# A change to a kernel

A Trainium2 kernel in Tile. Each change is traced through the code before it is run; then its result is given, and at the end why.

## The inputs

From the reference program:

~~~python
D_MODEL = 1024
BATCH = 1
SEQ = 512
DEPTH = 2
N_EVEN = (DEPTH + 1) // 2
N_ODD = DEPTH // 2
M_WIDTH = D_MODEL // 2
M_HEADS = 4
M_HEAD_DIM = M_WIDTH // M_HEADS
M_CONV = 4
QKV_BLOCK = 4
M_CHUNK = 64
S_WIDTH = D_MODEL // 2
S_GROUP = 16
S_GROUPS = S_WIDTH // S_GROUP
S_STATE = 64
DT_MIN = 1e-3
DT_MAX = 1e-1
IN_EVEN = 2 * M_WIDTH + S_WIDTH
MIX_EVEN = M_WIDTH + S_WIDTH
H_EXPAND = 128
H_HEADS = D_MODEL // H_EXPAND
H_WIDTH = H_HEADS * H_EXPAND
H_CHUNK = 64
IN_ODD = 4 * H_WIDTH
D_FF = -(-8 * D_MODEL // (3 * 256)) * 256
EPS = 1e-6
kernel_name = 'hybrid_mlstm_s5_hgrn2_trunk'
~~~

The reference program's inputs, by name, type and shape:

~~~text
x: float32 [1, 512, 1024]
norm_g: float32 [2, 4, 1024]
ab_w_in: float32 [1, 1024, 1536]
ab_conv_w: float32 [1, 4, 512]
ab_conv_b: float32 [1, 512]
ab_wq: float32 [1, 128, 4, 4]
ab_wk: float32 [1, 128, 4, 4]
ab_wv: float32 [1, 128, 4, 4]
ab_w_if: float32 [1, 1536, 8]
ab_b_if: float32 [1, 8]
ab_mh_gain: float32 [1, 512]
ab_skip: float32 [1, 512]
ab_a_re: float32 [1, 32, 64]
ab_a_im: float32 [1, 32, 64]
ab_log_dt: float32 [1, 32]
ab_b_re: float32 [1, 32, 64, 16]
ab_b_im: float32 [1, 32, 64, 16]
ab_c_re: float32 [1, 32, 16, 64]
ab_c_im: float32 [1, 32, 16, 64]
ab_d: float32 [1, 512]
ab_w_glu: float32 [1, 512, 512]
ab_b_glu: float32 [1, 512]
ab_w_out: float32 [1, 1024, 1024]
c_w_in: float32 [1, 1024, 4096]
c_lb_raw: float32 [2, 1024]
c_g_gain: float32 [1, 1024]
c_w_out: float32 [1, 1024, 1024]
ffn_w1: float32 [2, 1024, 2816]
ffn_w3: float32 [2, 1024, 2816]
ffn_w2: float32 [2, 2816, 1024]
~~~

## The kernel

This version passes the check below. Parts that the changes do not touch are left out, as marked.

~~~python
from contextlib import ExitStack
import numpy as np
import concourse.bacc as bacc
import concourse.bass as bass
import concourse.tile as tile
from concourse import mybir
from concourse.bass_utils import run_bass_kernel_spmd
F32 = mybir.dt.float32
F32R = mybir.dt.float32r
BF16 = mybir.dt.bfloat16
AF = mybir.ActivationFunctionType
ALU = mybir.AluOpType
PSUM = bass.MemoryType.PSUM
T = 512
D = 1024
KD = 8
# ... lines 17 to 28 left out
BANKS = {"mm": 4, "s": 2, "m": 2}
def table(**k):
    r, o = {}, 0
    for n, w in k.items():
        r[n] = (o, w)
        o += w
# ... lines 35 to 41 stand in the diff
        self.fr = dict(pe=0.0, v=0.0, a=0.0, g=0.0, d=0.0)
        self.tasks = []
        self.ev = {}
        self.n = 0
        self.table = None
        self.w = 0.0
        self.alone = False
    def spawn(self, gen, wake=0.0, prio=1):
        self.n += 1
        self.tasks.append([wake, prio, self.n, gen, None, None, 0.0])
    SLACK = 1.8
    def on(self, eng, t=0.0):
        return ["v" if eng == "tt" and self.alone else eng.replace("tt", "g"), t]
    def signal(self, key, t):
        self.ev[key] = t
    def run(self):
        while self.tasks:
            now = self.fr["pe"]
# ... lines 60 to 91 left out
    def _go(self, eng, after, cost):
        s = max(self.fr[eng], after, self.w)
        if eng == "v" and cost < 0.15 and after == 0.0:
            cost += 0.06
        self.fr[eng] = s + cost
        self.done = s + cost + self.LAT[eng]
        return self.done
# ... lines 99 to 102 left out
            n *= s
        return n
    def mm(self, out, lhsT, rhs, start=True, stop=True, after=0.0, beside=False):
# ... lines 106 to 112 stand in the diff
    def act(self, out, in_, func=AF.Copy, scale=1.0, bias=0.0, after=0.0):
        x = (0 if isinstance(scale, float) else 0.093) + (0 if isinstance(bias, float) else 0.093)
        t = self.SETS.get(func, self.table)
        if t != self.table:
            self.table = t
            self.nc.scalar.preload_act_table_set(t)
            self.fr["a"] = max(self.fr["a"], self.w) + 1.29
        self.nc.scalar.activation(out=out, in_=in_, func=func, scale=scale, bias=bias)
        return self._go("a", after, self._n(out) / 1200.0 + 0.08 + x)
    def tt(self, out, in0, in1, op, after=0.0, eng="v"):
        n = self._n(out)
        if eng == "v" or self.alone and op != ALU.pow:
            self.nc.vector.tensor_tensor(out=out, in0=in0, in1=in1, op=op)
            return self._go("v", after, n / 960.0 + 0.07)
        self.nc.gpsimd.tensor_tensor(out=out, in0=in0, in1=in1, op=op)
        return self._go("g", after, n * (0.00176 if op == ALU.mult and len(in0.shape) > 2 else 0.0022) + (0.2 + 0.17 * n if op == ALU.pow else 0.1))
    def ts(self, out, in0, s1, op0, s2=None, op1=ALU.bypass, after=0.0, eng="v"):
        n = self._n(out)
        e = self.nc.vector if eng == "v" else self.nc.gpsimd
        e.tensor_scalar(out=out, in0=in0, scalar1=s1, scalar2=s2, op0=op0, op1=op1)
        return self._go(eng, after, n / 1530.0 + (0.065 if isinstance(s1, float) else 0.12) if eng == "v" else n * 0.00096 + 0.1)
    def stt(self, out, in0, scalar, in1, op0, op1, after=0.0):
        self.nc.vector.scalar_tensor_tensor(out=out, in0=in0, scalar=scalar, in1=in1, op0=op0, op1=op1)
        return self._go("v", after, self._n(out) / 960.0 + 0.13)
    def scan(self, out, d0, d1, op0, op1, after=0.0):
        self.nc.vector.tensor_tensor_scan(out, d0, d1, 0.0, op0, op1)
        return self._go("v", after, self._n(out) / 480.0 + 0.07)
    def zero(self, out, value=0.0):
        self.nc.gpsimd.memset(out, value)
        return self._go("g", 0.0, self._n(out) * 0.0009 + 0.05)
    def dma(self, out, in_, after=0.0, mb=0.0):
# ... lines 144 to 146 left out
class Weights:
# ... lines 148 to 151 left out
        self.S, self.pool, self.chunks = S, pool, chunks
# ... lines 153 to 155 left out
    def load(self, i, after=0.0):
# ... lines 157 to 161 left out
        ts = []
# ... lines 163 to 168 left out
    def task(self):
        S = self.S
        ring = []
        for i in range(len(self.chunks)):
# ... lines 173 to 191 left out
            r, n, ts = self.raw.pop(i)
# ... lines 193 to 213 left out
class Kernel:
    def __init__(self, ctx, tc, a, out):
        self.ctx, self.tc, self.nc, self.a, self.out = ctx, tc, tc.nc, a, out
        self.S = Sched(tc.nc)
        self.cst = ctx.enter_context(tc.tile_pool(name="cst", bufs=1))
        self.per = ctx.enter_context(tc.tile_pool(name="per", bufs=1))
        self.wp = ctx.enter_context(tc.tile_pool(name="wp", bufs=1))
        self.ps = ctx.enter_context(tc.tile_pool(name="ps", bufs=4, space=PSUM))
        self.nbank = dict.fromkeys(BANKS, 0)
        self.X = self.per.tile([128, KD, 516], F32, name="X")
# ... lines 224 to 238 left out
    def alloc(self, tag):
        return (yield from self.allocs(tag, 1))[0]
    def allocs(self, tag, count):
        n0 = self.nbank[tag]
        self.nbank[tag] += count
        r = []
        for n in range(n0, n0 + count):
            if n >= BANKS[tag]:
                yield ("free", tag, n - BANKS[tag])
            r.append((self.ps.tile([128, 512], F32, name=f"b{tag}{n}", tag=tag, bufs=BANKS[tag]), ("free", tag, n)))
        return r
    def free(self, key):
        self.S.signal(key, self.S.done)
# ... lines 252 to 260 left out
    def pt(self, tag, shape=(128, 512), dt=F32, bufs=1):
        return self.per.tile(list(shape), dt, name=tag, tag=tag, bufs=bufs)
    def consts(self):
        S, nc, c = self.S, self.nc, self.cst
        p1 = c.tile([128, P1["n"]], F32, name="p1")
        p2 = c.tile([128, P2["n"]], F32, name="p2")
# ... lines 267 to 270 left out
        self.p2 = lambda n: get(p2, P2, n)
        self.ng = self.p1("ng").rearrange("p (l i k) -> p l i k", l=2, i=4)
        self.sel = self.p1("sel")
        self.ident, self.tri = self.p2("ident"), self.p2("tri")
# ... lines 275 to 296 left out
        S.spawn(late(), prio=0)
        S.nc.scalar.preload_act_table_set(S.SETS[AF.Sin])
        S.table = S.SETS[AF.Sin]
        self.mean = c.tile([128, 1], F32, name="mean")
        self.one = c.tile([128, 1], F32, name="one")
# ... lines 302 to 304 left out
        ps = self.ps.tile([128, 512], F32, name="warm", tag="m", bufs=BANKS["m"])
# ... lines 306 to 310 left out
    def rstd_cols(self, accs, nt, after=0.0):
        S = self.S
# ... lines 313 to 329 left out
    def rstd_rows(self, q, nt, tag, strided=False, after=0.0):
        S = self.S
        yield "p2"
        yield after
        ps, key = yield from self.alloc("m")
# ... lines 335 to 347 left out
    def prod(self, ps, chunk, xh, xl, ks, cols, first=True, last=True, kofs=0):
        S = self.S
# ... lines 350 to 361 left out
        S = self.S
        i = self.W.take()
        yield ("w", i)
        ps, key = yield from self.alloc("mm")
# ... lines 366 to 374 left out
        S.spawn(self.evac(evac(ps, slice(0, T), t), key), wake=t, prio=1.3)
    def start4(self, evacs, ready):
        S = self.S
# ... lines 378 to 382 left out
        for hf in range(2):
# ... lines 384 to 397 left out
    def out_phase(self, xh, xl, nk, src, dst, gi=None, nxt=None, need=None, k0=0):
        S = self.S
# ... lines 400 to 412 left out
        def ev(ps, cols, t, m):
# ... lines 414 to 416 left out
            hf = cols.start // 256
# ... lines 418 to 427 left out
            elif not alone:
                sq = self.pt(f"n{2 + m % 2}")
                t = S.act(sq[:, cols], self.y[m][:, cols], AF.Square, after=t)
                t = S.tt(acc[:, cols], acc[:, cols], sq[:, cols], ALU.add, after=t, eng="v" if m >= KD - 2 else "g")
            else:
                sq = self.rj if m == KD - 1 else self.pt("n4")
# ... lines 434 to 445 left out
        ids = [self.W.take() for _ in range(m0, KD)]
        for hf in range(2):
            cols = slice(256 * hf, 256 * hf + 256)
            for j, i in enumerate(ids):
                yield ("w", i)
                ps, key = yield from self.alloc("mm")
                for t in self.prod(ps[:, 0:256], i, xh, xl, range(k0, k0 + nk), cols, kofs=k0):
                    yield 0
                S.spawn(self.evac(ev(ps[:, 0:256], cols, t, m0 + j), key), wake=t)
                if hf == 1:
                    self.W.release(i)
    def junction(self, accs, cols, gi, nxt):
        S = self.S
        hf = cols.start // 256
        l, i = gi
        q, t = yield from self.rstd_cols([a[:, cols] for a in accs], 2, after=S.cur[0])
        rb, t = yield from self.rstd_rows(q, 2, self.rj[:, cols] if nxt or not hf else None, after=t)
        if nxt and hf == 0:
# ... lines 464 to 470 stand in the diff
            yield from self.finish(rb, cols, t)
            S.signal(("half", gi), t)
            return
        tk, low = [0.0] * KD, [None] * KD
        for k in range(KD + 2):
            yield t
            if k < KD:
                if hf == 0:
# ... lines 479 to 481 left out
                tk[k] = S.stt(tmp, self.y[k][:, cols], self.ng[:, l, i, k:k + 1], rb, ALU.mult, ALU.mult, after=t)
            if 0 < k <= KD:
                j = k - 1
                xk = self.x[j][:, cols]
                tmp = self.jt[j % 4 // 2][:, 256 * (j % 2):256 * (j % 2) + 256]
                tk[j] = S.tt(xk, xk, tmp, ALU.add, after=tk[j])
                low[j] = self.operand(j, cols, nxt, tk[j])
            if k > 1:
# ... lines 490 to 497 stand in the diff
            tk = []
            for j in (k, k + 1):
                yield t
                xk, tmp = self.x[j][:, cols], self.fin[j][:, cols]
                tk.append((xk, tmp, S.tt(tmp, self.y[j][:, cols], rb, ALU.mult, after=t)))
            for (xk, tmp, t1), eng in zip(tk, "gg" if k == 2 else "gv"):
                t1 = S.tt(xk, xk, tmp, ALU.add, after=t1, eng=eng)
            S.dma(self.out[:, k:k + 2, cols], self.X[:, k:k + 2, cols], after=max(S.fr["g"], t1), mb=0.26)
            t = max(t, S.fr["v"] - 0.6)
    def operand(self, k, cols, nxt, tk):
        S = self.S
        xk = self.x[k][:, cols]
# ... lines 510 to 528 stand in the diff
        self.xl = [None] * KD
        for k in range(KD):
            yield ("x", k)
            g = self.ng[:, nxt[0], nxt[1], k:k + 1]
            h = self.xh[k] = self.pt(f"xh{k}", dt=F32R)
            l = self.xl[k] = self.pt(f"xl{k}", dt=F32R)
            t = S.act(h, self.x[k], scale=g, after=self.tx[k])
            yield t
            t = S.stt(l, self.x[k], g, h.bitcast(F32), ALU.mult, ALU.subtract, after=t)
            S.signal((nxt, k, 1), t)
            S.spawn(self.square(k, nxt), prio=1.05)
    def square(self, k, nxt):
        S = self.S
        if k == 0:
            self.sums = yield from self.alloc("m")
        else:
            yield ("sq", k - 1)
        sq = self.Y[:, k]
# ... lines 547 to 554 left out
    def prenorm(self, nxt):
        S = self.S
        st = nxt == (0, 0)
        q, t = yield from self.rstd_cols(None if st else [self.acc2], 4, after=S.cur[0])
        self.rc = q
        S.signal(("rc", nxt), t)
        rb, t = yield from self.rstd_rows(q, 4, "n4", strided=st, after=t)
        self.rb = rb
        S.signal(("rb", nxt), t)
    def ffn(self, l, nxt):
        S = self.S
        me = (l, 2)
        with_pool = self.tc.tile_pool(name=f"ffn{l}", bufs=1)
        fp = with_pool.__enter__()
# ... lines 569 to 611 left out
    def lower_bound(self):
        S, c = self.S, self.cst
# ... lines 614 to 617 left out
        self.lb = c.tile([128, 8], F32, name="lb")
        self.oml = c.tile([128, 8], F32, name="oml")
        self.gg = self.p2("gg")
# ... lines 621 to 629 left out
    def mixer1(self, nxt):
        S = self.S
        me = (1, 0)
        pool = self.tc.tile_pool(name="mix1", bufs=1)
        fp = pool.__enter__()
# ... lines 635 to 702 left out
        def gates():
            for h in range(8):
# ... lines 705 to 715 left out
                tk = S.ts(a, a, -1.0, ALU.mult, 1.0, ALU.add, after=t, eng="g")
# ... lines 717 to 743 left out
        def head(h, em, d, b, dec, t4, t6):
# ... lines 745 to 751 left out
            pk, keyk = yield from self.alloc("s")
            for i in range(4):
                c = slice(128 * i, 128 * i + 128)
                tk = S.tp(pk[:, c], em[:, c], self.ident)
# ... lines 756 to 763 left out
            tk = S.act(kst, pk, after=tk)
# ... lines 765 to 787 left out
            for i in range(4):
# ... lines 789 to 795 left out
                to = S.mm(o[64:128], b[:, 128 * i + 64:128 * i + 128], st[:, 2 * i], start=False, stop=True,
                          beside=True)
            yield S.on("a", to)
            sq = self.pt("n6")
# ... lines 800 to 822 left out
        S.spawn(gates(), prio=1)
        S.spawn(heads(), prio=1)
# ... lines 825 to 852 left out
        yield from self.out_phase(oh, ol, KD, None, None, (1, 1), nxt, need=[("out1", h) for h in range(8)])
        pool.__exit__(None, None, None)
    def angle(self, r, th, k):
        S = self.S
# ... lines 857 to 861 left out
    def sincos(self, sn, cs, r, k, outs=None):
        S = self.S
        S.ts(r, r, 6.28, ALU.min, -6.28, ALU.max)
        t = S.act(k, r, AF.Sin, scale=0.5, after=S.fr["v"])
        t = S.act(sn, r, AF.Sin, scale=0.25, after=t)
# ... lines 867 to 869 left out
        S.ts(sn, sn, 2.0, ALU.mult, 2.0, ALU.add)
        for so, co, e in outs or [(sn, cs, None)]:
            c = (slice(None),) * 2 + (e,) if outs else slice(None)
            S.ts(co, cs[c], 1.0, ALU.add)
            S.tt(so, sn[c], k[c], ALU.mult)
    def s5_setup(self, fp):
        S, nc = self.S, self.nc
        w = lambda n, sh: fp.tile(list(sh), F32, name=n)
        tmp = [fp.tile([128, 512], F32, name=f"set{i}", tag=f"t{i}") for i in (2, 3, 4)]
        par = self.p1("s5").rearrange("p (i g) -> p i g", i=3)
        bri = self.setb[:, 0:512].rearrange("p (r g e) -> p r g e", r=2, g=16)
# ... lines 881 to 890 stand in the diff
        dt, th, mag, r, k, sn, cs, ar, ai, x1, x2, gr, gi, rho = [sm[:, i, :] for i in range(14)]
        are, aim = par[:, 0], par[:, 1]
        nc.vector.memset(k, float(np.float32(np.e)))
        def exp(o, x):
            t = S.tt(o, k, x, ALU.pow, after=max(td, S.fr["v"]), eng="g")
            S.ts(x2, x, float(1.0 - np.float32(np.e) / np.e), ALU.mult, 1.0, ALU.add)
# ... lines 897 to 910 stand in the diff
        yield from exp(mag, x1)
        yield S.on("v")
# ... lines 913 to 923 left out
        S.ts(x1, ar, -1.0, ALU.add)
# ... lines 925 to 928 left out
        yield S.on("v")
        S.tt(gi, gi, x1, ALU.subtract)
# ... lines 931 to 937 stand in the diff
        self.angle(r, th, k)
        yield S.on("v")
        S.ts(k, r, 12288.0, ALU.add)
        S.ts(k, k, 12288.0, ALU.subtract)
        S.tt(x1, r, k, ALU.subtract)
        ei = self.sel[:, 32:56].unsqueeze(1).broadcast_to([128, 16, 24])
        b24 = lambda z: z.unsqueeze(2).broadcast_to([128, 16, 24])
        yield S.on("v")
        S.tt(q24, b24(k), ei, ALU.mult)
        S.ts(k24, q24, 1.0 / TWO_PI, ALU.mult, MAGIC, ALU.add)
        yield S.on("v")
        S.ts(k24, k24, MAGIC, ALU.subtract)
# ... lines 950 to 957 left out
        for z, e in ((self.ra, slice(0, 8)), (self.rbb, slice(8, 24))):
            S.ts(z, r24[:, :, e], PI, ALU.min, -PI, ALU.max)
# ... lines 960 to 965 stand in the diff
                          for i in range(4)]
        g1 = gr.unsqueeze(2).broadcast_to([128, 16, 16])
        g2 = gi.unsqueeze(2).broadcast_to([128, 16, 16])
        S.tt(A1, g1, bri[:, 0], ALU.mult)
        S.tt(B1, g2, bri[:, 1], ALU.mult)
        yield S.on("v")
# ... lines 972 to 979 stand in the diff
        for e in range(1, 4):
            p, q = pc[:, :, :, (e - 1) // 2], pc[:, :, :, e // 2]
# ... lines 982 to 986 left out
            S.tt(pc[:, 0, :, e], x1, x2, ALU.subtract)
            t = S.tt(pc[:, 1, :, e], cs, dt, ALU.add)
            S.act(pb[:, :, :, 3 - e], pc[:, :, :, e - 1], after=t)
        S.tt(rho, mag, mag, ALU.mult)
# ... lines 991 to 1102 stand in the diff
            yield ("u", s)
        self.yh, self.yl = [None] * 4, [None] * 4
        U = self.U = [self.X[:, 4 + j, 0:T] for j in range(4)]
        for j in range(4):
            u = self.X[:, j, 0:T]
            ps, key = yield from self.alloc("s")
            for p in range(4):
                c = slice(128 * p, 128 * p + 128)
                t = S.tp(ps[:, c], u[:, c], self.ident)
            yield t
            S.act(U[j], ps, after=t)
            self.free(key)
        S.signal("ud", S.fr["pe"])
        v3 = lambda x: x.rearrange("p (g c) -> p g c", g=4)
        for j in range(4):
            yield ("WB", j)
            yield ("cs", j)
            t1, t2, t3, t4 = [fp.tile([128, T], F32, name=f"t{i}", tag=f"t{i}") for i in range(1, 5)]
            co, si = self.cs[j]
            pv = yield from self.allocs("s", 2)
# ... lines 1123 to 1129 stand in the diff
            S.tt(t1, vr, co, ALU.mult, after=t)
            yield S.on("v")
            S.tt(t4, vr, si, ALU.mult)
            self.free(kr)
            yield S.on("v")
            S.tt(t3, vi, co, ALU.mult)
# ... lines 1136 to 1143 stand in the diff
                S.zero(v3(z)[:, :, 0:1])
            yield S.on("v")
            S.tt(t1, t1, t2, ALU.add)
            yield S.on("v")
            rho = lambda p: self.rho[:, 4 * j + p:4 * j + p + 1].broadcast_to([128, 128])
            for p in range(4):
                c = slice(128 * p, 128 * p + 128)
# ... lines 1151 to 1153 left out
            for p in range(4):
                c = slice(128 * p, 128 * p + 128)
# ... lines 1156 to 1170 left out
    def rotations(self, fp):
        S = self.S
        v4 = lambda x: x.rearrange("p (g a b) -> p g a b", g=4, a=8)
        yield ("rc", (0, 0))
        for j in range(4):
            cs = fp.tile([128, 2, T], F32, name="csq", tag="S6", bufs=2) if j < 2 else self.Y[:, 2 * j:2 * j + 2]
            k = fp.tile([128, T], F32, name="tp", tag="tp")
            co, si = cs[:, 0], cs[:, 1]
            g4 = slice(4 * j, 4 * j + 4)
            yield S.on("v")
            t = S.tt(v4(si), self.ra[:, g4].unsqueeze(3).broadcast_to([128, 4, 8, 16]),
                     self.rbb[:, g4].unsqueeze(2).broadcast_to([128, 4, 8, 16]), ALU.add)
            yield S.on("a", t)
            S.act(k, si, AF.Sin, scale=-0.5, after=t)
            t = S.act(co, si, AF.Sin, scale=0.25, after=t)
            yield S.on("a", t)
            t = S.act(si, co, AF.Square, scale=2.0)
            S.act(co, k, AF.Square)
            yield S.on("v", t)
            t = S.stt(si, si, 2.0, k, ALU.subtract, ALU.mult, after=t)
            yield S.on("a")
            t = max(t, S.act(co, co, AF.Identity, scale=-2.0, bias=self.one))
            self.cs[j] = co, si
            S.signal(("cs", j), t)
            yield t
    def s5_out(self, fp, j, xr, xi):
# ... lines 1197 to 1218 stand in the diff
        self.free(key)
        self.yh[j] = fp.tile([128, T], F32R, name=f"yh{j}", tag=f"S1{j}")
        self.yl[j] = fp.tile([128, T], F32R, name=f"yl{j}", tag=f"S2{j}")
        t1_ = S.act(self.yh[j], U[j], after=t)
        yield S.on("v", t1_)
        t = S.tt(self.yl[j], U[j], self.yh[j].bitcast(F32), ALU.subtract, after=t1_)
        S.signal(("yl", j), t)
    def ml_setup(self, fp):
        S, nc = self.S, self.nc
        wq = self.p2("wqkv").rearrange("p (i j e) -> p i j e", i=3, j=4)
        wt = self.p2("wqkt").rearrange("p (i j e) -> p i j e", i=2, j=4)
        self.cv = self.p2("conv").rearrange("p (j i) -> p j i", j=4)
        self.hv = self.p2("hv").rearrange("p (i j) -> p i j", i=3)
        self.bif = self.p2("bif")
        self.wg = self.tts[:, 1536:1792].rearrange("p (z j g) -> p z j g", z=2, j=4)
        self.negm = fp.tile([128, 128], BF16, name="negm")
        self.idb = fp.tile([128, 128], BF16, name="idb")
        yield ("rc", (0, 0))
# ... lines 1237 to 1266 left out
        ps, key = yield from self.alloc("m")
# ... lines 1268 to 1274 left out
    def conv(self, j, t):
        S = self.S
# ... lines 1277 to 1279 left out
        yield S.act(y, x, AF.Identity, scale=w(3), bias=w(4), after=t)
# ... lines 1281 to 1287 left out
    def mlstm(self, fp):
        S, nc = self.S, self.nc
# ... lines 1290 to 1328 left out
        S.spawn(values(), prio=0.8)
        S.spawn(queries(), prio=1.15)
# ... lines 1331 to 1353 left out
        S.act(b, lf, AF.Abs, after=t)
# ... lines 1355 to 1357 left out
        S.stt(lf, lf, 0.0, b, ALU.min, ALU.subtract, after=t)
# ... lines 1359 to 1379 left out
        one = lambda h: self.sel[:, 62 + h:63 + h].broadcast_to([128, 128])
        P = [None] * 4
        def head(h):
# ... lines 1383 to 1385 left out
            pd, kd = yield from self.alloc("mm")
# ... lines 1387 to 1393 left out
            self.free(kd)
            ps, key = yield from self.alloc("m")
# ... lines 1396 to 1399 left out
            self.free(key)
            S.signal(("P", h), t)
        S.spawn(head(0), prio=1.2)
        S.spawn(head(1), prio=1.2)
        yield t
        ps, key = yield from self.alloc("m")
        for i in range(4):
# ... lines 1407 to 1413 stand in the diff
        tg = S.act(gate, ps[:, 0:384].rearrange("p (i z h) -> p i z h", i=4, z=3)[:, :, :, 0:4], after=t)
        tg = S.act(sold_, ps[:, 384:400], after=t)
        self.free(key)
        sold = lambda h, c: sold_[:, 4 * h + c:4 * h + c + 1]
        kw = []
        for i in range(4):
            if i == 2:
                for h in (2, 3):
                    yield ("P", h - 2)
                    S.spawn(head(h), prio=1.2)
            ps, key = yield from self.alloc("m")
            for h in range(4):
                t = S.tp(ps[:, tok[h]], xc[:, h, tok[i]], self.ident)
            yield S.on("v", max(t, tg))
            k_ = self.pt(f"xh{4 + i}")
            kw.append(k_)
            S.tt(k_.rearrange("p (h e) -> p h e", h=4), ps.rearrange("p (h e) -> p h e", h=4),
                 gate[:, i, 0].unsqueeze(2).broadcast_to([128, 4, 128]), ALU.mult, after=max(t, tg))
# ... lines 1432 to 1438 left out
        for i in range(4):
# ... lines 1440 to 1442 left out
            nxt = tc_[:]
# ... lines 1444 to 1468 left out
        S, nc = self.S, self.nc
# ... lines 1470 to 1509 left out
        ps, key = yield from self.alloc("mm")
# ... lines 1511 to 1538 left out
        S = self.S
# ... lines 1540 to 1545 left out
    def mixer0(self, nxt):
        S, nc = self.S, self.nc
        me = (0, 0)
        pool = self.tc.tile_pool(name="mix0", bufs=1)
        fp = pool.__enter__()
        self.setb = fp.tile([128, 1536], F32, name="setb")
        self.xc = fp.tile([128, 4, T], F32, name="xc")
        self.tts = fp.tile([128, 2048], F32, name="tts", tag="kT")
        for tag in ("S6", "S6", "tp", "t1", "t2", "t3", "t4", "e1", "e1") + tuple(
# ... lines 1555 to 1557 left out
        S.spawn(self.startup(me), prio=0)
        S.spawn(self.W.task(), prio=0.5)
        S.spawn(self.s5_setup(fp), prio=1.05)
        S.spawn(self.ml_setup(fp), prio=0.85)
        S.spawn(self.s5_main(fp), prio=1)
        S.spawn(self.mlstm(fp), prio=1.05)
        S.spawn(self.skip(), prio=1.1)
# ... lines 1565 to 1574 stand in the diff
        for j in range(4):
            i = self.W.take()
            for kk in range(2):
                yield ("w", i, kk if i == 0 else 0)
                wh, wl, tw = self.W.t[i]
                k = 2 * j + kk
                yield (me, k, 1)
                xs = [x[k].rearrange("p (c s) -> p s c", s=4) for x in (self.xh, self.xl)]
                for s in range(4):
                    ps, key = bs[s]
                    S.mm(ps, xs[0][:, s], wh[:, 512 * kk:512 * kk + 512], start=k == 0, stop=False, after=tw)
                    S.mm(ps, xs[0][:, s], wl[:, 512 * kk:512 * kk + 512], start=False, stop=False)
                    t = S.mm(ps, xs[1][:, s], wh[:, 512 * kk:512 * kk + 512], start=False, stop=k == KD - 1)
                    if k == KD - 1:
                        S.spawn(self.evac(evu(s, ps, t), key), wake=t, prio=0.6)
# ... lines 1590 to 1612 left out
        for j in range(4):
            yield from self.full(self.xh, self.xl, KD, evm(j))
            self.W.bias = 3.0
        for j in range(4):
# ... lines 1617 to 1622 stand in the diff
                    yield ("os", m - 2)
                sg = fp.tile([128, T], F32, name="sg", tag=f"t{1 + m % 2}")
                t = S.act(sg, ps, AF.Sigmoid, bias=self.hv[:, 2, m:m + 1], after=t)
                yield "read"
# ... lines 1627 to 1634 stand in the diff
                S.signal(("os", m), t)
            return f
        for g in range(2):
            i = self.W.take()
            yield ("w", i)
            for mm in range(2):
                for k in range(4):
                    yield ("yl", k)
                ps, key = yield from self.alloc("mm")
                for k in range(4):
                    for t in self.prod(ps, i, self.yh, self.yl, [k], slice(0, T), first=k == 0, last=k == 3,
                                       kofs=-4 * mm):
                        yield 0
                S.spawn(self.evac(evo(2 * g + mm)(ps, None, t), key), wake=t, prio=1)
# ... lines 1649 to 1662 left out
        yield from self.out_phase(osh, osl, 4, None, part, need=[("os", k) for k in range(4)])
        for i in range(4):
            yield ("om", i)
        S.spawn(tail(), prio=0)
# ... lines 1667 to 1669 left out
def chunks(I):
# ... lines 1671 to 1693 left out
    at = dict(q=0, f=8, g=24)
# ... lines 1695 to 1697 left out
    L += [mt(I["c_w_out"][0], 0, 8, m) for m in range(8)]
    L += ffn(1)
    return L
def layout(I):
    f = np.float32
    L = chunks(I)
    W = np.zeros((len(L), 128, 1024), f)
    for i, c in enumerate(L):
        W[i, :, :c.shape[1]] = c
    p = np.arange(128)
    pair = lambda z: z.reshape((16, 2 * 64) + z.shape[2:]).swapaxes(0, 1)
    ft = lambda z, n: z.reshape(n, 128).T
    sel = np.zeros((128, 66), f)
    sel[:, 0:32] = p[:, None] // 4 == np.arange(32)[None]
    sel[:, 32:40] = 16 * np.arange(8)
    sel[:, 40:56] = np.arange(16)
# ... lines 1714 to 1721 stand in the diff
    gsel = (p[:, None] % 32 == np.r_[0:4, [-1] * 28, 4:8][None]).astype(f)
    v1 = dict(ng=I["norm_g"].reshape(2, 4, 8, 128).transpose(3, 0, 1, 2),
              s5=np.stack([pair(I["ab_a_re"][0]), pair(I["ab_a_im"][0]),
                           pair(np.repeat(I["ab_log_dt"][0][:, None], 64, 1))], 1),
              sel=sel)
    v2 = dict(ident=np.eye(128, dtype=f), tri=tri, gsel=gsel,
              conv=np.concatenate([I["ab_conv_w"][0], I["ab_conv_b"]], 0).reshape(5, 4, 128).transpose(2, 1, 0),
# ... lines 1729 to 1735 stand in the diff
        "W": W,
        "p1": join(P1, v1),
        "p2": join(P2, v2),
        "s5bc": np.concatenate([pair(I[n][0]).reshape(128, -1) for n in ("ab_b_re", "ab_b_im")] +
                               [pair(I[n][0].swapaxes(1, 2)).reshape(128, -1) for n in ("ab_c_re", "ab_c_im")], 1),
        "wif": np.repeat(I["ab_w_if"][0].reshape(3, 4, 32, 1, 4, 8), 4, 3).transpose(2, 3, 0, 1, 4, 5)
        .reshape(128, 384),
    }
    return {k: np.ascontiguousarray(v) for k, v in a.items()}, [c.shape[1] for c in L]
def build(tc, a, out, widths):
    with ExitStack() as ctx:
        K = Kernel(ctx, tc, a, out.rearrange("k p t -> p k t"))
        S = K.S
        with tc.manual_schedule():
            K.W = Weights(S, K.wp, [a["W"][j, :, :n] for j, n in enumerate(widths)])
# ... lines 1751 to 1760 left out
def kernel(**inputs):
    I = {k: np.asarray(v) for k, v in inputs.items()}
# ... lines 1763 to 1771 left out
~~~

## The check

Each version is built for the chip and then run in the instruction-level simulator with its race detector on. The run must end, and the outputs must be finite and agree with the reference within bounds. A version can fail by a data race, a semaphore race, a deadlock, NaN or inf, wrong values, a read of memory that it has not written, or a refusal by the build. The simulator fills memory that was never written with NaN and refuses most reads of bytes that still belong to an earlier tile. Tile gives a tile its slot at its first write; tiles of one tag take their slots in the order in which the code first writes them, while other ready work may be reordered; a deadlock over slots is found when the kernel is built. The race detector takes semaphore waits and drains, with what follows from them, as order. Queue order serves between TensorE's matmuls and transposes, except in the row-tile case below; on another engine it does not order a compute instruction's write after an earlier compute instruction's read, whatever the distance. It also counts as data races, when nothing orders them, two engines on one PSUM bank and 32-partition quadrant, reads included; two matmuls from different row tiles of one tiling mode into one bank and quadrant; and two Pool instructions in which different Q7 cores both read or both write the same 16 partitions, the cores being counted from each operand's start partition. A wait on an engine's compute instruction covers its earlier compute instructions. Most reads of SBUF or PSUM bytes last written under another tensor's name are refused, padding included.

## Change 1, to the kernel above

~~~diff
--- before.py
+++ after.py
@@ -35,7 +35,7 @@
     r["n"] = o
     return r
 P1 = table(ng=64, s5=48, sel=66)
-P2 = table(ident=128, tri=128, gsel=36, conv=20, wqkv=48, wqkt=32, hv=12, lb=16, gg=8, dd=16, bif=1)
+P2 = table(ident=128, tri=128, gsel=36, conv=20, wqkv=48, wqkt=32, hv=12, lb=16, gg=8, dd=8, dm=16, bif=1)
 class Sched:
     def __init__(self, nc):
         self.nc = nc
@@ -106,7 +106,7 @@
         p = 4 if lhsT.dtype == F32 else 1
         n = 12 if beside else max(self._n(out), 32 * p)
         self.nc.tensor.matmul(out, lhsT=lhsT, rhs=rhs, start=start, stop=stop, skip_group_check=True)
-        return self._go("pe", after, p * n / 2400.0 + 0.003)
+        return self._go("pe", after, p * n / 2400.0 + 0.003 if lhsT.dtype != F32R else n * 0.000428 + 0.0085)
     def tp(self, out, in_, ident, after=0.0):
         self.nc.tensor.transpose(out, in_, ident)
         return self._go("pe", after, 0.107)
@@ -464,7 +464,7 @@
             self.jt = self.pt("n6"), self.pt("n4")
             self.xh = [None] * KD
             self.xl = [None] * KD
-            self.acc2 = self.pt("n1")
+            S.spawn(self.sums_of(nxt), prio=2)
         if hf:
             yield ("half", gi)
         if nxt is None:
@@ -490,8 +490,6 @@
                 low[k - 2]()
             t = max(t, S.fr["v"] - 0.6)
         S.signal(("half", gi), t)
-        if hf == 1:
-            S.spawn(self.prenorm(nxt), wake=max(S.fr["g"], S.fr["v"], self.tsq))
     def finish(self, rb, cols, t):
         S = self.S
         for k in range(0, KD, 2):
@@ -510,19 +508,22 @@
         h, l = self.xh[k][:, cols], self.xl[k][:, cols]
         g = self.ng[:, nxt[0], nxt[1], k:k + 1]
         t1 = S.act(h, xk, scale=g, after=tk)
-        if k == 0:
-            S.act(self.acc2[:, cols], xk, AF.Square, after=tk)
-        else:
-            sq = self.pt(f"n{2 + k % 2}")
-            self.tsq = S.act(sq[:, cols], xk, AF.Square, after=tk)
-            if k < KD - 1 or not cols.start:
-                S.tt(self.acc2[:, cols], self.acc2[:, cols], sq[:, cols], ALU.add, after=self.tsq)
+        ts = S.act(self.y[k][:, cols], xk, AF.Square, after=tk)
+        if cols.start:
+            S.signal((nxt, "sq", k), ts)
         def low():
             t2 = S.stt(l, xk, g, h.bitcast(F32), ALU.mult, ALU.subtract, after=t1)
-            if k == KD - 1 and cols.start:
-                self.tsq = S.tt(self.acc2[:, cols], self.acc2[:, cols], sq[:, cols], ALU.add, after=self.tsq)
             S.signal((nxt, k, cols.start // 256), t2)
         return low
+    def sums_of(self, nxt):
+        S = self.S
+        yield (nxt, "sq", 0)
+        self.acc2 = self.pt("n1")
+        for k in range(1, KD):
+            yield (nxt, "sq", k)
+            yield S.on("v")
+            t = S.tt(self.acc2, self.y[0] if k == 1 else self.acc2, self.y[k], ALU.add)
+        S.spawn(self.prenorm(nxt), wake=t)
     def startup(self, nxt):
         S = self.S
         self.xh = [None] * KD
@@ -881,10 +882,10 @@
         cri = self.setb[:, 768:1280].rearrange("p (r g e) -> p r g e", r=2, g=16)
         pb = self.setb[:, 1280:1408].rearrange("p (r g s) -> p r g s", r=2, g=16)
         pc = self.setb[:, 1408:1536].rearrange("p (r g s) -> p r g s", r=2, g=16)
-        self.WC = [[fp.tile([128, 4, 128], F32, name=f"WC{i}{q}", tag=f"S{3 + i}{q}") for q in range(4)]
-                   for i in range(2)]
-        m1 = self.WC
-        self.TT = fp.tile([128, 16, 128], F32, name="TT", tag="S5")
+        M = [fp.tile([128, 16, 4, 16], F32, name=f"M{i}", tag=f"S4{i}") for i in range(2)]
+        self.WC = [[fp.tile([128, 8, 4, 2, 16], F32, name=f"WC0{z}", tag=f"S3{z}") for z in range(2)]]
+        self.TT = fp.tile([128, 16, 4, 2, 16], F32, name="TT", tag="S5")
+        self.kkp = self.tts[:, 0:896].rearrange("p (g u s e) -> p g u s e", g=4, u=2, s=7)
         td = self.t1
         yield td
         sm = w("s5sm", (128, 14, 16))
@@ -897,14 +898,17 @@
             yield t
             S.tt(o, o, x2, ALU.mult, after=t)
         def zeros():
-            for q in range(4):
-                for i in range(2):
-                    yield S.on("g")
-                    S.zero(self.WC[i][q])
-                S.signal(("z", q), S.fr["g"])
-            yield S.on("g")
-            S.zero(self.TT)
+            for z in self.WC[0] + [self.TT, self.kkp[:, :, :, 4:7]]:
+                yield S.on("g")
+                S.zero(z)
             S.signal("tz", S.fr["g"])
+        def zeros1():
+            yield "m1"
+            self.WC.append([fp.tile([128, 8, 4, 2, 16], F32, name=f"WC1{z}", tag=f"S4{z}") for z in range(2)])
+            for z in self.WC[1]:
+                yield S.on("g")
+                S.zero(z)
+            S.signal("tz1", S.fr["g"])
         yield from exp(dt, par[:, 2])
         S.tt(x1, are, dt, ALU.mult)
         S.tt(th, aim, dt, ALU.mult)
@@ -931,7 +935,7 @@
         S.tt(gr, gr, cs, ALU.add)
         S.tt(gi, gi, x2, ALU.mult)
         S.tt(gr, gr, x2, ALU.mult)
-        self.ra = self.tts[:, 1792:1920].rearrange("p (g e) -> p g e", g=16)
+        self.ra = self.tts[:, 1168:1296].rearrange("p (g e) -> p g e", g=16)
         self.rbb = self.setb[:, 512:768].rearrange("p (g e) -> p g e", g=16)
         q24, k24, r24 = [z[:, 0:384].rearrange("p (g e) -> p g e", g=16) for z in tmp]
         S.ts(th, r, 4.0, ALU.mult)
@@ -960,6 +964,7 @@
         self.cs = {}
         S.spawn(self.rotations(fp), wake=S.fr["v"], prio=1)
         S.spawn(zeros(), prio=0.6)
+        S.spawn(zeros1(), prio=0.6)
         yield "setb"
         yield S.on("v")
         A1, B1, A2, B2 = [tmp[i // 2][:, 256 * (i % 2):256 * (i % 2) + 256].rearrange("p (g e) -> p g e", g=16)
@@ -972,8 +977,8 @@
         S.tt(A2, g1, bri[:, 1], ALU.mult)
         S.tt(B2, g2, bri[:, 0], ALU.mult)
         yield S.on("v")
-        S.tt(bri[:, 0], A1, B1, ALU.subtract)
-        S.tt(bri[:, 1], A2, B2, ALU.add)
+        S.tt(M[0][:, :, 3], A1, B1, ALU.subtract)
+        S.tt(M[1][:, :, 3], A2, B2, ALU.add)
         yield S.on("v")
         S.ts(pc[:, 0, :, 0], ar, 0.0, ALU.add)
         S.ts(pc[:, 1, :, 0], ai, 0.0, ALU.add)
@@ -991,112 +996,109 @@
         S.tt(rho, rho, rho, ALU.mult)
         self.rho = rho
         yield max(S.fr["v"], S.fr["a"] + 0.2)
-        oab = [self.pt("n5"), self.pt("n0"), self.tts[:, 1024:1536]]
-        def outer(w, z, ns, p, ip, m, im, op):
+        oab = [self.pt("n5"), self.pt("n0"), self.setb[:, 0:512]]
+        def outer(dst, z, ns, p, ip, m, im, op):
             g = slice(8 * z, 8 * z + 8)
             pp = lambda i: p[:, i, g, 0:ns].unsqueeze(3).broadcast_to([128, 8, ns, 16])
-            mm = lambda i: m[:, i, g].unsqueeze(2).broadcast_to([128, 8, ns, 16])
+            mm = lambda i: m[i][:, g].unsqueeze(2).broadcast_to([128, 8, ns, 16])
             nonlocal no
-            A4, B4 = [o[:, 0:128 * ns].rearrange("p (g s e) -> p g s e", g=8, s=ns) for o in (oab[1 + no], oab[0])]
             no = 1 - no
+            v = [o[:, 0:128 * ns].rearrange("p (g s e) -> p g s e", g=8, s=ns) for o in oab]
+            B4, A4 = (v[no], dst[:, g, 0:ns]) if ns == 3 else (v[0], v[1 + no])
+            yield S.on("v")
             S.tt(B4, pp(ip[1]), mm(im[1]), ALU.mult)
             yield S.on("v")
             S.tt(A4, pp(ip[0]), mm(im[0]), ALU.mult)
             yield S.on("v")
             t = S.tt(A4, A4, B4, op)
-            for y in range(2):
-                d = w[2 * z + y].rearrange("p g (s u e) -> p g s u e", s=4, u=2)
-                yield S.on("a", t)
+            if ns == 4:
                 for u in range(2):
                     h = slice(64 * u, 64 * u + 64)
-                    t = S.act(d[h, :, 0:ns, u, :], A4[h, 4 * y:4 * y + 4], after=t)
+                    yield S.on("a", t)
+                    t = S.act(dst[z][h, :, :, u, :], A4[h], after=t)
             return t
-        no = nt = 0
-        kk, kx, nci = self.tts[:, 0:512], self.tts[:, 512:1024], self.tts[:, 512:768]
-        kd = self.tts[:, 1024:1536].rearrange("p (g u q) -> p g u q", g=16, u=2)
-        ci = [cri[:, 0].rearrange("p g e -> p (g e)"), nci]
-        S.ts(nci, cri[:, 1].rearrange("p g e -> p (g e)"), -1.0, ALU.mult)
-        self.WB = [[None] * 4, [None] * 4]
-        def turn(q, t):
+        no = 0
+        nci = self.tts[:, 896:1168]
+        ci = [self.setb[:, 768:1040], nci]
+        S.zero(nci[:, 256:272])
+        S.ts(nci[:, 0:256], self.setb[:, 1024:1280], -1.0, ALU.mult)
+        self.WB = [None] * 4
+        two = [slice(64 * u, 64 * u + 64) for u in range(2)]
+        def turn(z, t):
             yield "p2"
-            for i in range(2):
-                wb = fp.tile([128, 4, 128], F32, name=f"WB{i}{q}", tag=f"S{1 + i}{q}")
-                self.WB[i][q] = wb
+            for q in (2 * z, 2 * z + 1):
+                wb = self.WB[q] = fp.tile([128, 2, 4, 64], F32, name=f"WB{q}", tag=f"S1{q}")
                 ps, key = yield from self.alloc("s")
-                for p in range(4):
-                    tp = S.tp(ps[:, 128 * p:128 * p + 128], m1[i][q][:, p, :], self.ident, after=t)
+                for i in range(2):
+                    for p in range(4):
+                        for h in two:
+                            tp = S.mm(ps[h, 256 * i + 64 * p:256 * i + 64 * p + 64],
+                                      M[i][h, 4 * q + p].rearrange("p s e -> p (s e)"), self.ident[h, h], after=t,
+                                      beside=h.start > 0)
                 yield tp
-                S.act(wb, ps.rearrange("p (g x) -> p g x", x=128), after=tp)
+                ta = S.act(wb, ps.rearrange("p (i g x) -> p i g x", i=2, x=64), after=tp)
                 self.free(key)
-            S.signal(("WB", q), S.fr["a"] + 0.2)
-            ps, key = yield from self.alloc("s")
-            for p in range(4):
-                c = slice(64 * q + 32 * (p // 2), 64 * q + 32 * (p // 2) + 32)
-                o = ps[32 * p:32 * p + 32, 0:128]
-                S.mm(o, ci[0][:, c], m1[0][q][:, p, :], start=True, stop=False, beside=p > 0)
-                tp = S.mm(o, ci[1][:, c], m1[1][q][:, p, :], start=False, stop=True, beside=p > 0)
-            nonlocal nt
-            nt += 1
-            if nt == 4:
+                S.signal(("WB", q), ta)
+            pk = yield from self.allocs("s", 2)
+            for y in range(2):
+                for i in range(2):
+                    for u, h in enumerate(two):
+                        for p in range(4):
+                            g = 8 * z + 4 * y + p
+                            tp = S.mm(pk[u][0][32 * p:32 * p + 32, 64 * y:64 * y + 64], ci[i][h, 16 * g:16 * g + 32],
+                                      M[i][h, g].rearrange("p s e -> p (s e)"), start=i == 0, stop=i == 1,
+                                      beside=p > 0)
+            if z == 1:
                 S.signal("m1", tp)
             yield tp
-            t = S.act(kk[:, 128 * q:128 * q + 128], ps[:, 0:128], after=tp)
-            self.free(key)
-            S.signal(("kk", q), t)
+            for u in range(2):
+                t = S.act(self.kkp[:, 2 * z:2 * z + 2, u, 0:4],
+                          pk[u][0][:, 0:128].rearrange("p (g s e) -> p g s e", g=2, s=4), after=tp)
+                self.free(pk[u][1])
+            S.signal(("kk", z), t)
+        bb = [M[i][:, :, 3] for i in range(2)]
         for z in range(2):
-            yield ("z", 2 * z + 1)
-            for i in range(2):
-                for q in (2 * z, 2 * z + 1):
-                    d = m1[i][q].rearrange("p g (s u e) -> p g s u e", s=4, u=2)
-                    for u in range(2):
-                        h = slice(64 * u, 64 * u + 64)
-                        S.act(d[h, :, 3, u, :], bri[h, i, 4 * q:4 * q + 4])
-            yield from outer(m1[0], z, 3, pb, (0, 1), bri, (0, 1), ALU.subtract)
-            t = yield from outer(m1[1], z, 3, pb, (0, 1), bri, (1, 0), ALU.add)
-            for q in (2 * z, 2 * z + 1):
-                S.spawn(turn(q, t), wake=t, prio=2)
-            yield S.on("v")
+            yield from outer(M[0], z, 3, pb, (0, 1), bb, (0, 1), ALU.subtract)
+            t = yield from outer(M[1], z, 3, pb, (0, 1), bb, (1, 0), ALU.add)
+            S.spawn(turn(z, t), wake=t, prio=2)
         yield "m1"
         S.cur[1] = 0.95
-        S.spawn(self.toeplitz(kk, kx, kd), prio=0.9)
-        oab[2] = self.setb[:, 0:512]
+        S.spawn(self.toeplitz(), prio=0.9)
+        yield "tz"
+        cr = [cri[:, i] for i in range(2)]
         for z in range(2):
-            yield S.on("v")
-            yield from outer(self.WC[0], z, 4, pc, (0, 1), cri, (0, 1), ALU.subtract)
+            yield from outer(self.WC[0], z, 4, pc, (0, 1), cr, (0, 1), ALU.subtract)
+        yield S.on("v")
         S.ts(pc, pc, -1.0, ALU.mult)
+        yield "tz1"
         for z in range(2):
-            yield S.on("v")
-            t = yield from outer(self.WC[1], z, 4, pc, (0, 1), cri, (1, 0), ALU.add)
-            for q in (2 * z, 2 * z + 1):
-                S.signal(("WC", q), t)
-    def toeplitz(self, kk, kx, kd):
-        S = self.S
-        for q in range(4):
-            yield ("kk", q)
-        ps, key = yield from self.alloc("s")
-        for g in range(4):
-            c = slice(128 * g, 128 * g + 128)
-            t = S.tp(ps[:, c], kk[:, c], self.ident)
-        yield t
-        k4 = kd.rearrange("p (a b) u q -> p a b u q", b=2)
-        for b in range(2):
-            src = ps.rearrange("p (a z) -> p a z", z=64)[:, :, 48 * b:48 * b + 16]
-            t = S.tt(k4[:, :, b], src.unsqueeze(2).broadcast_to([128, 8, 2, 16]),
-                     self.sel[:, 56:58].unsqueeze(1).unsqueeze(3).broadcast_to([128, 8, 2, 16]), ALU.mult, after=t)
-        self.free(key)
-        kf = kd.rearrange("p g u q -> p g (u q)")
-        kx = kx.rearrange("p (g x) -> p g x", g=16)
-        q = slice(96, 128)
-        S.tt(kx[q], self.ident[q, 96:128].unsqueeze(1).broadcast_to([32, 16, 32]),
-             self.p2("dd")[q].unsqueeze(2).broadcast_to([32, 16, 32]), ALU.mult)
-        t = S.tt(kf[q], kf[q], kx[q], ALU.add)
+            t = yield from outer(self.WC[1], z, 4, pc, (0, 1), cr, (1, 0), ALU.add)
+            S.signal(("WC", z), t)
+    def toeplitz(self):
+        S = self.S
+        for z in range(2):
+            yield ("kk", z)
         yield "tz"
+        dk = self.tts[:, 1296:1424].rearrange("p (g u e) -> p g u e", g=4, u=2)
+        yield S.on("v")
+        S.tt(dk, self.p2("dd").rearrange("p (g u) -> p g u", u=2).unsqueeze(3).broadcast_to([128, 4, 2, 16]),
+             self.p2("dm").unsqueeze(1).unsqueeze(1).broadcast_to([128, 4, 2, 16]), ALU.mult)
+        k3 = self.kkp[:, :, :, 3]
+        t = S.tt(k3, k3, dk, ALU.add)
         for t_ in range(4):
-            for s in range(t_ + 1):
-                src = 32 * (s + 3 - t_)
-                yield S.on("a", t)
-                S.act(self.TT[32 * s:32 * s + 32, :, 32 * t_:32 * t_ + 32], kf[src:src + 32], after=t)
-        S.signal("TT", S.fr["a"])
+            ps, key = yield from self.alloc("s")
+            for q in range(4):
+                for u in range(2):
+                    tp = S.mm(ps[64 * u:64 * u + 64, 128 * q:128 * q + 128],
+                              self.kkp[:, q, u, 3 - t_:7 - t_].rearrange("p s e -> p (s e)"), self.ident, after=t,
+                              beside=u > 0)
+            yield tp
+            for u in range(2):
+                h = slice(64 * u, 64 * u + 64)
+                yield S.on("a", tp)
+                ta = S.act(self.TT[h, :, t_, u], ps.rearrange("p (g q) -> p g q", q=32)[h, :, 0:16], after=tp)
+            self.free(key)
+        S.signal("TT", ta)
     def s5_main(self, fp):
         S = self.S
         for s in range(4):
@@ -1123,7 +1125,9 @@
             for i in range(2):
                 for p in range(4):
                     c = slice(128 * p, 128 * p + 128)
-                    t = S.mm(pv[i][0][:, c], self.WB[i][j][:, p, :], U[j][:, c])
+                    for u in range(2):
+                        h = slice(64 * u, 64 * u + 64)
+                        t = S.mm(pv[i][0][h, c], self.WB[j][h, i, p], U[j][h, c], beside=u > 0)
             yield t
             (vr, kr), (vi, ki) = pv
             yield S.on("v", t)
@@ -1136,8 +1140,8 @@
             yield S.on("v")
             t = S.tt(t2, vi, si, ALU.mult)
             self.free(ki)
-            xr = fp.tile([128, T], F32, name=f"xr{j}", tag=f"S1{j}")
-            xi = fp.tile([128, T], F32, name=f"xi{j}", tag=f"S2{j}")
+            xr = fp.tile([128, T], F32, name=f"xr{j}", tag=f"S2{j}")
+            xi = fp.tile([128, T], F32, name=f"xi{j}", tag=f"S1{j}")
             yield S.on("tt", t)
             tb_ = S.tt(t3, t3, t4, ALU.subtract, after=t, eng="g")
             for z in (xr, xi):
@@ -1197,22 +1201,15 @@
         S = self.S
         U = self.U
         yield "TT"
-        yield ("WC", j)
+        yield ("WC", j // 2)
         ps, key = yield from self.alloc("mm")
-        for p in range(4):
-            c = slice(128 * p, 128 * p + 128)
-            S.mm(ps[:, c], U[j][:, c], self.TT[:, 4 * j + p, :], start=True, stop=False)
-            S.mm(ps[:, c], xr[:, c], self.WC[0][j][:, p, :], start=False, stop=False)
-            t = S.mm(ps[:, c], xi[:, c], self.WC[1][j][:, p, :], start=False, stop=True)
-        yield S.on("a", t)
-        t = S.act(U[j].rearrange("p (t g q) -> p g t q", t=4, g=4), ps.rearrange("p (g t q) -> p g t q", g=4, t=4),
-                  after=t)
-        self.free(key)
-        yield t
-        ps, key = yield from self.alloc("mm")
-        for i in range(4):
-            c = slice(128 * i, 128 * i + 128)
-            t = S.tp(ps[:, c], U[j][:, c], self.ident)
+        for t_ in range(4):
+            o = slice(128 * t_, 128 * t_ + 128)
+            for n, (w, x) in enumerate(((self.TT[:, 4 * j:4 * j + 4], U[j]), (self.WC[0][j // 2][:, 4 * (j % 2):], xr),
+                                        (self.WC[1][j // 2][:, 4 * (j % 2):], xi))):
+                for p in range(4):
+                    t = S.mm(ps[32 * p:32 * p + 32, o], w[:, p, t_].rearrange("p u q -> p (u q)"),
+                             x[:, 128 * p:128 * p + 128], start=n == 0, stop=n == 2, beside=p > 0)
         yield S.on("a", t)
         t = S.act(U[j].rearrange("p (c t) -> p t c", t=4), ps.rearrange("p (t c) -> p t c", t=4),
                   AF.Gelu_apprx_tanh, after=t)
@@ -1407,7 +1404,7 @@
             t = S.tp(ps[:, 96 * i:96 * i + 68], K2[0:68, tok[i]], self.ident[0:68, 0:68])
         for h in range(4):
             t = S.mm(ps[:, 384 + 4 * h:388 + 4 * h], one(h), c3(K2)[:, :, 127])
-        yield ("WC", 3)
+        yield ("WC", 1)
         gate = self.setb[:, 1280:1328].rearrange("p (i z h) -> p i z h", i=4, z=3)
         sold_ = self.setb[:, 1328:1344]
         yield t
@@ -1565,10 +1562,8 @@
         def evu(s, ps, t):
             yield ("rc", me)
             yield S.on("a")
-            for j in range(4):
-                u = self.X[:, j, 0:T].rearrange("p (g s e) -> p g s e", g=4, s=4)
-                t = S.act(u[:, :, s, :], ps[:, 128 * j:128 * j + 128].rearrange("p (g e) -> p g e", g=4),
-                          scale=self.rc[:, s:s + 1], after=t)
+            u = self.X[:, 0:4, 0:T].rearrange("p j (g s e) -> p j g s e", g=8, s=4)[:, :, :, s]
+            t = S.act(u, ps.rearrange("p (j g e) -> p j g e", j=4, g=8), scale=self.rc[:, s:s + 1], after=t)
             S.signal(("u", s), t)
         bs = yield from self.allocs("s", 2)
         bs += yield from self.allocs("mm", 2)
@@ -1617,6 +1612,7 @@
             yield from self.full(self.xh, self.xl, KD, evz(j))
         S.signal("zmd", S.fr["pe"])
         osh, osl = [None] * 4, [None] * 4
+        os2 = {}
         def evo(m):
             def f(ps, cols, t):
                 if m > 1:
@@ -1627,8 +1623,10 @@
                 yield S.on("v", t)
                 t = S.tt(sg, sg, self.X[:, 4 + m, 0:T], ALU.mult, after=t)
                 yield S.on("a", t)
-                osh[m] = fp.tile([128, T], F32R, name=f"osh{m}", tag=f"S3{m}")
-                osl[m] = fp.tile([128, T], F32R, name=f"osl{m}", tag=f"S4{m}")
+                if m % 2 == 0:
+                    os2[m // 2] = [fp.tile([128, 2, T], F32R, name=f"{n}{m // 2}", tag=f"{tag}{m // 2}")
+                                   for n, tag in (("osh", "S3"), ("osl", "S4"))]
+                osh[m], osl[m] = [z[:, m % 2] for z in os2[m // 2]]
                 t1 = S.act(osh[m], sg, after=t)
                 yield S.on("v", t1)
                 t = S.tt(osl[m], sg, osh[m].bitcast(F32), ALU.subtract, after=t1)
@@ -1714,8 +1712,10 @@
     sel[:, 56:58] = (p[:, None] // 16) % 2 == np.arange(2)[None]
     sel[0:64, 58:62] = p[0:64, None] % 32 == np.arange(4)[None]
     sel[64:, 62:66] = np.arange(64)[:, None] == np.arange(4)[None]
-    dd = np.zeros((128, 16), f)
-    dd[96:] = I["ab_d"][0].reshape(16, 32).T
+    dd = np.zeros((4, 32, 4, 2), f)
+    dd[:, 0:16] = I["ab_d"][0].reshape(4, 4, 2, 16).transpose(1, 3, 0, 2)
+    dd = dd.reshape(128, 8)
+    dm = (p[:, None] % 32 == np.arange(16)[None]).astype(f)
     bif = np.zeros((128, 1), f)
     bif[0:4, 0], bif[32:36, 0] = I["ab_b_if"][0].reshape(2, 4)
     tri = (p[:, None] <= p[None]).astype(f)
@@ -1729,7 +1729,7 @@
               wqkv=np.stack([I[n][0].reshape(4, 128, 4).swapaxes(0, 1) for n in ("ab_wq", "ab_wk", "ab_wv")], 1),
               wqkt=np.stack([I[n][0].swapaxes(1, 2).reshape(4, 128, 4).swapaxes(0, 1) for n in ("ab_wq", "ab_wk")], 1),
               hv=np.stack([ft(I["ab_mh_gain"][0], 4), ft(I["ab_skip"][0], 4), ft(I["ab_b_glu"][0], 4)], 1),
-              lb=I["c_lb_raw"].reshape(2, 8, 128).transpose(2, 0, 1), gg=ft(I["c_g_gain"][0], 8), dd=dd, bif=bif)
+              lb=I["c_lb_raw"].reshape(2, 8, 128).transpose(2, 0, 1), gg=ft(I["c_g_gain"][0], 8), dd=dd, dm=dm, bif=bif)
     join = lambda tab, v: np.concatenate([v[n].reshape(128, -1) for n in tab if n != "n"], 1)
     a = {
         "x": I["x"][0].T.reshape(8, 128, T),
~~~

### Trace

1. Hunks in order.
- `P2`: `dd` 16→8 columns, new `dm` 16.
- `mm`: cost model only.
- `junction`, `operand`, `sums_of`: squares go into `self.y[k]`; `acc2` (tag n1) is summed by a new task that spawns `prenorm`.
- `s5_setup` head: `M[0..1]` [128,16,4,16] on tags S40, S41; `WC[0]` on S30, S31; `TT` 5-D; `kkp` = `tts[:, 0:896]`.
- `zeros`, `zeros1`: Pool memsets; `WC[1]` on S40, S41 after "m1".
- `ra` moves to `tts[:, 1168:1296]`; B-bar is written to `M[i][:, :, 3]`.
- `outer`: `oab[2]` = `setb[:, 0:512]`; writes M directly for ns=3.
- `nci` = `tts[:, 896:1168]`; `turn(z)`: transposes become half-partition matmuls; kernel matmuls into two "s" banks `pk`.
- `toeplitz`: `dk` = `tts[:, 1296:1424]`, matmuls with `ident`.
- `s5_main`: half-partition matmuls into `pv`; xr/xi tags swap.
- `s5_out`: 32-partition output matmuls, one "mm" bank.
- `("WC", 1)`, `evu` single activation, `os2` paired tiles, host `dd`, `dm`.

2. `tts` map: kkp 0:896 (4·2·7·16 = 896), nci 896:1168, ra 1168:1296, dk 1296:1424, wg 1536:1792. The ranges are disjoint. `ci[0]` = `setb[:, 768:1040]` with last slice 16·15:16·15+32 = 240:272 reads 16 columns of c_im, which belong to the `setb` load (that load is left out). `ci[1][:, 256:272]` is written by `S.zero(nci[:, 256:272])`, so no unwritten byte is read there.

3. `sums_of`. In trip k of the junction, `S.stt(tmp, self.y[k][:, cols], ...)` reads y[k]; `operand(k)` runs at trip k+1 and overwrites `y[k][:, cols]`, after that read. Half 0 writes columns 0:256 only, so half 1's y survives until its own `stt`. The signal fires only with `cols.start`, and half 1 waits on `("half", gi)`, so both halves hold squares when `sums_of` reads all 512 columns. Is n1 still in use? It is allocated after `(nxt, "sq", 0)`, which follows half 1's `rstd_cols`. The sum y0+…+y7 is complete.

4. M. Slot 3 of all 16 groups is written by the two `S.tt`; `outer` with ns=3 writes slots 0:3 for `g` = 0:8, then 8:16, reading `bb` (slot 3) and scratch `v[no]`, which alternates n0 and n5. `turn(z)` reads groups 8z..8z+7 only, all written by then. `oab[2]` is `bri`, used only for ns=4, after `bri` was last read by A1..B2.

5. The transpose block of `turn`:
`S.mm(ps[h, 256*i + 64*p : ... + 64], M[i][h, 4*q+p]..., self.ident[h, h], beside=h.start > 0)`.
For h=0:64: lhsT [64,64] from partition 0, rhs `ident[0:64, 0:64]`, output partitions 0:64, tile (0,0). For h=64:128: operands from partition 64, output 64:128, tile (64,64). The Trainium skill, "TensorE: Matmul & The Clock Gate", says the row position follows the operands' start partition and the column position the output's. Two row tiles write one bank, so is this a conflict? Row tile 0 writes quadrants 0,1 and row tile 64 writes quadrants 2,3; the check counts a race only for one bank and quadrant. The Trainium skill, "PSUM — Partial Sum Buffer", quotes the vendor more broadly (row tiles on one bank), but its measured collision is for bank × quadrant. Columns: i=1, p=3 gives 448:512; the bank is fully written before `S.act(wb, ...)`. No shared quadrant here.

6. The `pk` block. `pk[u][0][32p:32p+32, 64y:64y+64]`, lhsT `ci[i][h, 16g:16g+32]` [64,32], rhs [64,64]. Row tile u goes to bank `pk[u]`, so each bank sees one row tile; that is the purpose of `allocs("s", 2)`. Accumulation: y=0,i=0 start in each quadrant p; y=0,i=1 adds; y=1,i=0 start clears the bits of quadrant p after group y=0 has ended; y=1,i=1 adds. Each quadrant holds one open group at a time. Columns 0:128 are written and read.

7. Bank reuse across row tiles: can the next tenant of an "s" bank write a quadrant with another row tile? For instance a transpose block with tile (0,0) in quadrants 0,1 lands in the bank that `pk[1]` (row 64) used. The new tile gets its slot after release, which depends on the ScalarE read, which waited on the earlier matmuls. These are semaphore waits, so the writes are ordered. Slot ordering: `allocs` advances `nbank` by 2 first. With turn(0) and turn(1) interleaved, each single alloc is freed after its own activation without waiting on a later number, and tiles are created only after the `free` signal. No cycle appears.

8. Tags S40/S41. `zeros1` waits for "m1", signalled after the last matmul of z=1. Could turn(0)'s `pk` matmuls, which read M, be written after that? turn(0) starts earlier; its `allocs` numbers precede turn(1)'s `pk` numbers provided turn(0) reaches them first, since it has two whole `outer` calls of head start, and turn(1) cannot obtain its banks until turn(0)'s are freed. The reads therefore precede the zeroing. Sizes: M, WC and `os2` tiles are all 1024 fp32, 4 KiB. `os2[0]` replaces the z=0 WC tiles, last read by `s5_out` j=0,1; `evo` runs after all `("yl", k)`. The pre-touch list of tags in `mixer0` is left out.

9. `toeplitz`. `kkp` slots 0:4 come from the activations (g 0:2, 2:4; both u), slots 4:7 from the memset; `yield "tz"` and both `("kk", z)` precede the reads. lhsT `kkp[:, q, u, 3-t_:7-t_]` spans 0..6 over t_=3..0, contiguous 64 columns, all 128 partitions: one row tile, column tiles 0 and 64. Output column 32p+e' for e'<16 is group 4q+p, so `[h, :, 0:16]` with g=16, q=32 picks the valid halves and drops the overlap rows. `TT[h, :, t_, u]` is filled; the other u stays zero. `dd[32p+e, q, u]` = d[((4q+p)·2+u)·16+e] and `dm` places it on the diagonal of slot 3, the zero lag: row s of t_ reads slot 3−t_+s, which is 3 at s=t_ and zero for s>t_.

10. Layout change. `evu` now stores columns as (g=8, s, e=16), so a 128-column block p is (u, s, e); after the transpose, partition half u holds (s,e) of group u. `WB[j][h, i, p]` is [(s e), 64 states] on half u, and `U[j][h, c]` matches. These matmuls are again tiles (0,0) and (64,64) into disjoint quadrants of `pv[i]`, each start and stop. TT rows (u,s,e) agree. The `evu` output has three free dims j, g, e.

11. `s5_out`. Output `ps[32p:32p+32, 128t_:...]`, lhsT [128,32], full row tile. For each t_, n=0 starts in each quadrant and n=1,2 add; the next t_ clears bits only after the group ended. `WC[..][j//2][:, 4*(j%2):][:, p]` is group 8(j//2)+4(j%2)+p = 4j+p. Output partitions 32p+16u+q, columns (t,c), which is the layout the Gelu activation reads. U[j] is overwritten after all its readers. `xi` on S1j follows the last reads of `WB[j]`; `("WC", 1)` follows the last read of `pc`.

12. No printed line gives a certain fault. The riskiest new access is the pair of row tiles writing one bank in `turn` and `s5_main`; `ps[h, ...]` and `pv[i][0][h, c]` keep them in different quadrants, and `pk[u]` separates banks where quadrants coincide. A race report there or a slot order in the omitted lines remains possible, but the forecast is a pass.

Verdict before the run: it passes the check (chance of passing: 66 in 100).

### Result

The version passed the check. It also gave the right result on a Trainium2 chip.

## Why change 1 passed

A near version failed with a data race:

~~~text
PsumBankConflict: PSUM bank conflict (core 0): PE WRITE(bs4_564) and the earlier PE WRITE(bs4_564) both use PSUM bank 2, partitions 0-31, and nothing orders them: the earlier instruction is PE instruction #175 and engine PE is only synchronized with PE instructions through #154. PSUM collision: two Tensor Engine matmuls from different row tiles (stationary operands at SBUF partitions 0 and 64, tiling mode 64x32) write the same PSUM bank quadrant (partitions 0-31 and 0-31) without ordering. The PE array runs different row tiles of one tiling mode concurrently; on trn2 this is NRT error 1004 (PSUM_COLLISION) at 4 or more fp32 columns per matmul and silently wrong sums at 1-2 columns.
[cut]
~~~

From that version to this one (the hunks that bear on the fault; 2 others are left out):

~~~diff
--- before.py
+++ after.py
@@ -1025,39 +1025,41 @@
         self.WB = [None] * 4
         two = [slice(64 * u, 64 * u + 64) for u in range(2)]
-        def turn(q, t):
+        def turn(z, t):
             yield "p2"
-            wb = self.WB[q] = fp.tile([128, 2, 4, 64], F32, name=f"WB{q}", tag=f"S1{q}")
-            ps, key = yield from self.alloc("s")
-            for i in range(2):
-                for p in range(4):
-                    for h in two:
-                        tp = S.mm(ps[h, 256 * i + 64 * p:256 * i + 64 * p + 64],
-                                  M[i][h, 4 * q + p].rearrange("p s e -> p (s e)"), self.ident[h, h], after=t,
-                                  beside=h.start > 0)
-            yield tp
-            S.act(wb, ps.rearrange("p (i g x) -> p i g x", i=2, x=64), after=tp)
-            self.free(key)
-            S.signal(("WB", q), S.fr["a"] + 0.2)
-            ps, key = yield from self.alloc("s")
-            for u, h in enumerate(two):
+            for q in (2 * z, 2 * z + 1):
+                wb = self.WB[q] = fp.tile([128, 2, 4, 64], F32, name=f"WB{q}", tag=f"S1{q}")
+                ps, key = yield from self.alloc("s")
                 for i in range(2):
                     for p in range(4):
-                        g = 4 * q + p
-                        tp = S.mm(ps[32 * p:32 * p + 32, 64 * u:64 * u + 64], ci[i][h, 16 * g:16 * g + 32],
-                                  M[i][h, g].rearrange("p s e -> p (s e)"), start=i == 0, stop=i == 1, beside=p > 0)
-            nonlocal nt
-            nt += 1
-            if nt == 4:
+                        for h in two:
+                            tp = S.mm(ps[h, 256 * i + 64 * p:256 * i + 64 * p + 64],
+                                      M[i][h, 4 * q + p].rearrange("p s e -> p (s e)"), self.ident[h, h], after=t,
+                                      beside=h.start > 0)
+                yield tp
+                ta = S.act(wb, ps.rearrange("p (i g x) -> p i g x", i=2, x=64), after=tp)
+                self.free(key)
+                S.signal(("WB", q), ta)
+            pk = yield from self.allocs("s", 2)
+            for y in range(2):
+                for i in range(2):
+                    for u, h in enumerate(two):
+                        for p in range(4):
+                            g = 8 * z + 4 * y + p
+                            tp = S.mm(pk[u][0][32 * p:32 * p + 32, 64 * y:64 * y + 64], ci[i][h, 16 * g:16 * g + 32],
+                                      M[i][h, g].rearrange("p s e -> p (s e)"), start=i == 0, stop=i == 1,
+                                      beside=p > 0)
+            if z == 1:
                 S.signal("m1", tp)
             yield tp
-            t = S.act(self.kkp[:, q, :, 0:4], ps[:, 0:128].rearrange("p (u s e) -> p u s e", u=2, s=4), after=tp)
-            self.free(key)
-            S.signal(("kk", q), t)
+            for u in range(2):
+                t = S.act(self.kkp[:, 2 * z:2 * z + 2, u, 0:4],
+                          pk[u][0][:, 0:128].rearrange("p (g s e) -> p g s e", g=2, s=4), after=tp)
+                self.free(pk[u][1])
+            S.signal(("kk", z), t)
         bb = [M[i][:, :, 3] for i in range(2)]
         for z in range(2):
             yield from outer(M[0], z, 3, pb, (0, 1), bb, (0, 1), ALU.subtract)
             t = yield from outer(M[1], z, 3, pb, (0, 1), bb, (1, 0), ALU.add)
-            for q in (2 * z, 2 * z + 1):
-                S.spawn(turn(q, t), wake=t, prio=2)
+            S.spawn(turn(z, t), wake=t, prio=2)
         yield "m1"
         S.cur[1] = 0.95
~~~

The most fragile place is the block in `turn` whose stationary operand `ci[i][h, 16 * g:16 * g + 32]` starts at partition 0 for u=0 and at 64 for u=1 (two row tiles, 64x32), while the output quadrant follows `p` alone. The deciding rule is in the message and the check, and the Trainium skill, "PSUM — Partial Sum Buffer", measures it on trn2: two matmuls from different row tiles of one tiling mode must not write one bank and quadrant unordered.

The near version wrote `ps[32 * p:32 * p + 32, 64 * u:64 * u + 64]`: one bank, u choosing only columns. The message names PE #175, bank 2, partitions 0-31, operands at 0 and 64; among the printed lines only this block has the 64x32 mode, and partitions 0-31 are its p=0 matmuls, one of u=0 and one of u=1.

This version takes `pk = yield from self.allocs("s", 2)` and writes `pk[u][0][32 * p:32 * p + 32, 64 * y:64 * y + 64]`, so each bank sees one row tile, and the two column ranges hold y instead of u.

The 64x64 pairs `ps[h, ...]` and `pv[i][0][h, c]` share a bank, but write partitions 0:64 and 64:128. That page also quotes the vendor barring row tiles from a whole bank, which is stricter than the message; the chip run gave the right result with these pairs.

The trace in hindsight. Step 6 decided it: each `pk[u]` bank sees one row tile.

Step 8's "turn(1) cannot obtain its banks until turn(0)'s are freed" is false in general: `allocs` waits only on number n−2. It holds only if turn(0) drew its numbers first, which step 8 guessed from the head start.

Step 7's "semaphore waits" rested on Tile's slot release, not a printed line. Step 2 rested on the omitted `setb` load, step 8 on the omitted tag list.

The pass settles step 12's doubts: no race report on the 64x64 pairs, no slot deadlock.

To carry over. When a change splits matmuls into row tiles (operands from partitions 0 and 64), list bank and output quadrant for each tile. Where two row tiles of one tiling mode write the same bank and quadrant and nothing orders them, different columns do not separate them; give each its own PSUM tile.
